# A change to a kernel

A Trainium2 kernel in raw Bass. Each change is traced through the code before it is run; then its result is given, and at the end why.

## The inputs

From the reference program:

~~~python
D_MODEL = 1024
BATCH = 1
SEQ = 512
DEPTH = 1
D_MIX = D_MODEL
D_A = D_MIX // 2
A_GROUPS = 4
A_DH = D_A // A_GROUPS
A_CHUNK = 128
D_B = D_MIX - D_A
B_HEADS = 8
B_DH = D_B // B_HEADS
B_BLOCK = 256
B_TOPK = 3
B_QCHUNK = 64
D_IN_PROJ = 2 * D_A + 3 * D_B
D_PLE = 256
N_GROUPS = 4
EXP_PER_GROUP = 8
N_EXPERTS = N_GROUPS * EXP_PER_GROUP
D_FF_EXP = 256
TOP_K_EXP = 2
MOE_TCHUNK = 2048
EPS = 1e-6
NEG = -1e30
kernel_name = "hymba_gmlp_moba_hiermoe_block"
_drawn_inputs = setup_inputs
def setup_inputs(seed: int = 0) -> dict:
    key = jax.random.key(seed)
    ks = jax.random.split(key, 24)
    f = jnp.float32
    nrm = lambda k, shape, s: jax.random.normal(k, shape, f) * s
    gain = lambda k, shape: 1.0 + 0.05 * jax.random.normal(k, shape, f)
    L = DEPTH
    return {
        "x": jax.random.normal(ks[0], (BATCH, SEQ, D_MODEL), f),
        "p": jax.random.normal(ks[1], (DEPTH, BATCH, SEQ, D_PLE), f),
        "g_mix": gain(ks[2], (L, D_MODEL)),
        "w_in": nrm(ks[3], (L, D_MODEL, D_IN_PROJ), D_MODEL ** -0.5),
        "g_v_a": gain(ks[4], (L, D_A)),
        "w_s": nrm(ks[5], (L, A_GROUPS, A_CHUNK, A_CHUNK), A_CHUNK ** -0.5),
        "b_s": 1.0 + 0.1 * jax.random.normal(ks[6], (L, A_GROUPS, A_CHUNK), f),
        "g_q": gain(ks[7], (L, B_DH)),
        "g_k": gain(ks[8], (L, B_DH)),
        "g_out_a": gain(ks[9], (L, D_A)),
        "g_out_b": gain(ks[10], (L, D_B)),
        "w_out": nrm(ks[11], (L, D_MIX, D_MODEL), D_MIX ** -0.5),
        "g_ffn": gain(ks[12], (L, D_MODEL)),
        "w_group": nrm(ks[13], (L, D_MODEL, N_GROUPS), D_MODEL ** -0.5),
        "w_expert": nrm(ks[14], (L, D_MODEL, N_EXPERTS), D_MODEL ** -0.5),
        "w_gate_e": nrm(ks[15], (L, N_EXPERTS, D_MODEL, D_FF_EXP), D_MODEL ** -0.5),
        "w_up_e": nrm(ks[16], (L, N_EXPERTS, D_MODEL, D_FF_EXP), D_MODEL ** -0.5),
        "w_down_e": nrm(ks[17], (L, N_EXPERTS, D_FF_EXP, D_MODEL), D_FF_EXP ** -0.5),
        "g_ple": gain(ks[18], (L, D_MODEL)),
        "w_ple": nrm(ks[19], (L, D_PLE, D_MODEL), D_PLE ** -0.5),
        "w_ple_gate": nrm(ks[20], (L, D_MODEL, D_MODEL), D_MODEL ** -0.5),
    }
def setup_inputs(seed=0):
    import zlib
    import numpy as np
    out = dict(_drawn_inputs(seed))
    spreads = {}
    factors = {'g_ple': 8.0}
    for name, (base, spread) in spreads.items():
        noise = np.random.default_rng([zlib.crc32(name.encode()), seed]).standard_normal(out[name].shape)
        drawn = base * np.exp(spread * noise) if base else spread * noise
        out[name] = __import__('jax').numpy.asarray(drawn.astype(out[name].dtype))
    for name, factor in factors.items():
        out[name] = (out[name] * factor).astype(out[name].dtype)
    return out
~~~

## The kernel

This version passes the check below. Parts that the changes do not touch are left out, as marked.

~~~python
import concourse.bass as bass
from concourse import mybir
from contextlib import ExitStack
F32 = mybir.dt.float32
BF16 = mybir.dt.bfloat16
I32 = mybir.dt.int32
U32 = mybir.dt.uint32
ALU = mybir.AluOpType
ACT = mybir.ActivationFunctionType
AX = mybir.AxisListType
P = 128
S = 512
D = 1024
NT = S // P
KD = D // P
DA = 512
GA = 4
H, DH = 8, 64
E, FF = 32, 256
NG, EPG = 4, 8
BLK = 64
RING = 6
NPAIR = E // 2
PAIRS = 2 * S
NR = NPAIR + (PAIRS - 1) // BLK + 2
N_SMALL = 13
EPS = 1e-6
NEG = -1e30
BIG = 3e38
MAGIC = float(0x5F3759DF)
def hybrid_layer(nc, x, p, g_mix, w_in, g_v_a, w_s, b_s, g_q, g_k, g_out_a, g_out_b, w_out, g_ffn,
                 w_group, w_expert, w_gate_e, w_up_e, w_down_e, g_ple, w_ple, w_ple_gate, out):
    x_v = x[0].rearrange("(t p) d -> t p d", p=P)
    out_v = out[0].rearrange("(t p) d -> t p d", p=P)
# ... lines 35 to 37 left out
    wple_v = w_ple[0].rearrange("(k p) n -> p k n", p=P)
    wpg_v = w_ple_gate[0].rearrange("(p k) n -> p (k n)", k=KD)
    gate_v = w_gate_e[0].rearrange("e (p k) f -> e p (k f)", k=KD)
    up_v = w_up_e[0].rearrange("e (p k) f -> e p (k f)", k=KD)
    down_v = w_down_e[0].rearrange("e (c p) d -> e p c d", p=P)
    hn_dram = nc.dram_tensor("hn_rows", [S, D], F32, kind="Internal").ap()
    y_dram = nc.dram_tensor("y_rows", [PAIRS, D], F32, kind="Internal").ap()
    y_v = y_dram.rearrange("(k t p) d -> t p k d", k=2, p=P)
    ctx = ExitStack()
    with ctx:
        def sb(name, shape, dt=F32):
            return ctx.enter_context(nc.sbuf_tensor(name, shape, dt))
        def sem(name):
            return ctx.enter_context(nc.semaphore(name))
        h = sb("h", [P, NT, D])
        mem = sb("mem", [P, 3 * 12288 + 8960])
        slots = [mem[:, n * 6144:(n + 1) * 6144].rearrange("p (a b) -> p a b", a=3) for n in range(RING)]
        a1 = mem[:, 12288:24576]
        a2 = mem[:, 24576:36864]
        work = mem[:, 36864:]
        xnT = a1[:, 0:4096].rearrange("p (k t) -> p k t", k=KD)
        qTz = a1[:, 0:4096].rearrange("p (h t) -> p h t", h=H)
# ... lines 60 to 62 left out
        hnT = a1[:, 8192:12288].rearrange("p (k t) -> p k t", k=KD)
        win = a2[:, 0:8192].rearrange("p (b k n) -> p b k n", b=2, k=KD)
        wout = a2[:, 0:8192].rearrange("p (k n) -> p k n", k=KD)
        kT = a2[:, 8192:10240].rearrange("p (j t) -> p j t", j=4)
        v_b = a2[:, 10240:12288].rearrange("p (t n) -> p t n", t=NT)
        wple = a2[:, 8192:10240].rearrange("p (k n) -> p k n", k=2)
        p_sb = a2[:, 10240:11264].rearrange("p (t n) -> p t n", t=NT)
        pT = a2[:, 11264:12288].rearrange("p (k t) -> p k t", k=2)
        chunks = (u_a, v_a, q_b, k_b, v_b)
        yT = work[:, 0:4096].rearrange("p (k t) -> p k t", k=8)
        pW = work[:, 0:4096].rearrange("p (t n) -> p t n", t=NT)
        probs = work[:, 4096:6144].rearrange("p (i k) -> p i k", i=NT)
        PT = work[:, 6144:8704].rearrange("p (b c q) -> p b c q", b=2, c=10)
        xs = work[:, 6144:8192].rearrange("p (b d) -> p b d", b=2)
        junk = work[:, 5120:6144]
        sqs = work[:, 4096:4608]
        wsT = work[:, 4608:5120].rearrange("p (g t) -> p g t", g=GA)
        wsb = work[:, 8192:8704].rearrange("p (g s) -> p g s", g=GA)
        xg = work[:, 4096:5120]
        xgT = work[:, 5120:6144].rearrange("p (k s) -> p k s", k=KD)
        ysb = work[:, 6144:7168]
        sil = work[:, 8192:8448].rearrange("p (b f) -> p b f", b=2)
        act = work[:, 8448:8704].rearrange("p (b f) -> p b f", b=2)
        aT = work[:, 8704:8960].rearrange("p (b f) -> p b f", b=2)
        wpg = a1[:, 0:8192].rearrange("p (k n) -> p k n", k=KD)
        yg = [a2[:, b * 2048:(b + 1) * 2048].rearrange("p (k d) -> p k d", k=2) for b in range(2)]
        hpT = a2[:, 4096:6144].rearrange("p (b k t) -> p b k t", b=2, k=KD)
        sg = a2[:, 6144:7168].rearrange("p (b n) -> p b n", b=2)
        gva = sb("gva", [P, DA])
        ident = sb("ident", [P, P])
# ... lines 93 to 103 left out
        ssn = sb("ssn", [P, 3, 32])
        rsn = sb("rsn", [P, 3, 32])
        ssab = sb("ssab", [P, 2, NT])
        rsab = sb("rsab", [P, 2, NT])
        rt = sb("rt", [P, 32])
        mx = sb("mx", [P, H * NT])
        nmx = sb("nmx", [P, H * NT])
        rsum = sb("rsum", [P, H * NT])
        rrec = sb("rrec", [P, H * NT])
        scratch = a2[:, 0:4096]
        used = [0]
        def tmp(*shape, rows=P, dt=F32):
            n, at = 1, used[0]
            for d in shape:
                n *= d
            used[0] += n
            assert used[0] <= 4096
            v = scratch[0:rows, at:at + n]
            if dt is not F32:
                v = v.bitcast(dt)
            names = "abc"[:len(shape)]
            return v.rearrange(f"p ({' '.join(names)}) -> p {' '.join(names)}", **dict(zip(names, shape)))
        lgT = tmp(S, rows=NG + E)
        lg = tmp(NT, NG + E)
        r4 = tmp(NT, 4)
        oh_g = tmp(NT, NG)
# ... lines 130 to 140 left out
        chunks_of = tmp(E)
        nr = tmp(NPAIR)
        incl = tmp(NPAIR)
        base = tmp(NPAIR)
        z0 = tmp(E)
        Ri = tmp(NT, E, dt=I32)
# ... lines 147 to 152 left out
        ohs = tmp(2 * NT, P)
        ohb = tmp(2 * NT, NR)
        tbl = tmp(NR)
        tb2 = tmp(NR)
        regf = tmp(49)
        Mb = sb("Mb", [P, NT, E], BF16)
        cw = sb("cw", [P, 2, NT])
        gidx = sb("gidx", [P, NR], U32)
        sidx = sb("sidx", [P, NR], U32)
        gcol = sb("gcol", [P, 1], U32)
        scol = sb("scol", [P, 1], U32)
        regs = sb("regs", [P, 49], I32)
        rowv = sb("rowv", [P, 2, NT])
        n64 = sb("n64", [P, EPG])
        odd64 = sb("odd64", [P, NPAIR, 2])
        first = sb("first", [P, EPG])
        slf = sb("slf", [P, P])
        ps = [ctx.enter_context(nc.psum_tensor(f"ps{i}", [P, 512], F32)) for i in range(8)]
# ... lines 171 to 175 left out
        ld_ple = sem("ld_ple")
        ld_gu = [sem(f"ld_gu{b}") for b in range(RING)]
        ld_down = [sem(f"ld_down{b}") for b in range(RING)]
        ld_wpg = sem("ld_wpg")
        ld_xg = sem("ld_xg")
        ld_yg = [sem(f"ld_yg{b}") for b in range(2)]
        st_hn = [sem(f"st_hn{b}") for b in range(2)]
        st_y = sem("st_y")
        st_out = sem("st_out")
# ... lines 185 to 216 left out
        sb_read = sem("sb_read")
        wo_done = sem("wo_done")
        h_ready = sem("h_ready")
        lgt_done = sem("lgt_done")
# ... lines 221 to 230 left out
        pp_ready = sem("pp_ready")
        pw_done = sem("pw_done")
        pw_ready = sem("pw_ready")
        xgt_done = sem("xgt_done")
        xgt_ready = sem("xgt_ready")
        gu_done = sem("gu_done")
        sil_ready = sem("sil_ready")
        act_ready = sem("act_ready")
        at_done = sem("at_done")
        at_ready = sem("at_ready")
        block_done = sem("block_done")
        ysb_ready = sem("ysb_ready")
        h2_ready = sem("h2_ready")
        pg_done = sem("pg_done")
        sg_ready = sem("sg_ready")
        sg_used = sem("sg_used")
        out_ready = sem("out_ready")
        dve_step = sem("dve_step")
        pool_step = sem("pool_step")
        column_ready = sem("column_ready")
        ORDER = [2, 3, 1, 4, 0]
        block = ctx.enter_context(nc.Block())
        @block.sync
        def _(sp):
            def load_expert(slot, gate, up, down):
                sp.dma_start(slots[slot][:, 0], gate).then_inc(ld_gu[slot], 16)
                sp.dma_start(slots[slot][:, 1], up).then_inc(ld_gu[slot], 16)
                sp.dma_start(slots[slot][:, 2].rearrange("p (c d) -> p c d", c=2), down).then_inc(ld_down[slot], 16)
            def load_static(e):
                load_expert(e % RING, gate_v[e], up_v[e], down_v[e])
            def load_at(slot, e):
                load_expert(slot, gate_v[bass.ds(e, 1)].rearrange("a p n -> p (a n)"),
                            up_v[bass.ds(e, 1)].rearrange("a p n -> p (a n)"),
                            down_v[bass.ds(e, 1)].rearrange("a p c d -> p (a c) d"))
            for t in range(NT):
                sp.dma_start(h[:, t], x_v[t]).then_inc(ld_x[t], 16)
            for n in range(2):
                sp.dma_start(win[:, n], win_v[:, :, ORDER[n] * 512:ORDER[n] * 512 + 512]).then_inc(ld_win[n], 16)
            load_static(0)
            load_static(1)
            for n in range(2, 5):
                sp.wait_ge(proj_done, NT * (n - 1))
                sp.dma_start(win[:, n % 2], win_v[:, :, ORDER[n] * 512:ORDER[n] * 512 + 512])\
                    .then_inc(ld_win[n % 2], 16)
            for b, n in ((1, 3), (0, 4)):
                sp.wait_ge(proj_done, NT * (n + 1))
                sp.dma_start(wout[:, 4 * b:4 * b + 4], wout_v[:, 4 * b:4 * b + 4]).then_inc(ld_wout[b], 16)
            sp.wait_ge(pv_done, H)
            sp.dma_start(wple, wple_v).then_inc(ld_ple, 16)
            sp.dma_start(p_sb, p_v).then_inc(ld_ple, 16)
            sp.wait_ge(yat_done, NT)
            load_static(2)
            for t in range(NT):
                sp.wait_ge(xs_ready[1], t + 1)
                sp.dma_start(hn_dram[t * P:t * P + P], xs[:, t % 2]).then_inc(st_hn[t % 2], 16)
            sp.wait_ge(lgt_done, 1)
            load_static(3)
            sp.wait_ge(idx_ready, 1)
            load_static(4)
            sp.wait_ge(pw_done, 2 * NT)
            load_static(5)
            with sp.Fori(0, 4) as i:
                for s in range(3):
                    used_at = sp.value_load(regs[0:1, bass.ds(3 * i + (NPAIR + s), 1)], min_val=2, max_val=2 * NR)
                    sp.wait_ge(block_done, used_at + 2)
                    for w in range(2):
                        sp.wait_ge(ld_gu[(2 * s + w - 1) % RING], 32 * i + (64 if s + w else 32))
                        load_at(2 * s + w, 6 * i + (6 + 2 * s + w))
            for q in (NPAIR - 4, NPAIR - 3):
                used_at = sp.value_load(regs[0:1, NPAIR + q:NPAIR + q + 1], min_val=2, max_val=2 * NR)
                sp.wait_ge(block_done, used_at + 2)
                if q == NPAIR - 4:
                    for w in range(2):
                        sp.wait_ge(ld_gu[(E - 3 + w) % RING], 32 * ((E - 3 + w) // RING + 1))
                        load_static(E - 2 + w)
                else:
                    sp.dma_start(wpg, wpg_v.rearrange("p (k n) -> p k n", k=KD)).then_inc(ld_wpg, 16)
            rounds = sp.value_load(regs[0:1, 48:49], min_val=NPAIR, max_val=NR - 2)
            sp.wait_ge(st_y, 16 * rounds)
            for t in range(NT):
                if t >= 2:
                    sp.wait_ge(h2_ready, 2 * (t - 1))
                sp.dma_start(yg[t % 2], y_v[t]).then_inc(ld_yg[t % 2], 16)
            for t in range(NT):
                sp.wait_ge(out_ready, t + 1)
                sp.dma_start(out_v[t], h[:, t]).then_inc(st_out, 16)
            sp.wait_ge(st_out, 16 * NT)
        @block.gpsimd
        def _(pool):
            steps = [0]
            def link(ins):
                steps[0] += 1
                ins.then_inc(pool_step, 1)
                pool.wait_ge(pool_step, steps[0])
            link(pool.memset(ident[:, :], 0.0))
            link(pool.affine_select(out=ident[:, :], in_=ident[:, :], compare_op=ALU.not_equal, fill=1.0, base=0,
                                    pattern=[[-1, P]], channel_multiplier=1))
            link(pool.memset(causal[:, :], 0.0))
            link(pool.affine_select(out=causal[:, :], in_=causal[:, :], compare_op=ALU.is_ge, fill=NEG, base=0,
                                    pattern=[[-1, P]], channel_multiplier=1))
            link(pool.memset(ones_b[:, :], 1.0))
            link(pool.affine_select(out=earlier[:, :], in_=ones_b[:, :], compare_op=ALU.is_gt, fill=0.0, base=0,
                                    pattern=[[1, P]], channel_multiplier=-1))
            for dst, pattern, first_value, mult in ((rowv, [[S, 2], [P, NT]], 1, 1), (n64, [[BLK, EPG]], 0, 0),
                                                    (odd64, [[0, NPAIR], [BLK, 2]], 0, 0),
                                                    (first, [[-1, EPG]], EPG, 0), (slf, [[1, P]], 0, 0)):
                link(pool.iota(dst[:], pattern=pattern, base=first_value, channel_multiplier=mult,
                               allow_small_or_imprecise_dtypes=True))
            pool.memset(ones1[:, :], 1.0).then_inc(consts, 1)
            pool.wait_ge(ws_ready, 1)
            pool.affine_select(out=wsT, in_=wsT, compare_op=ALU.is_ge, fill=0.0, base=0,
                               pattern=[[0, GA], [1, P]], channel_multiplier=-1).then_inc(ws_ready, 1)
            pool.wait_ge(ws_ready, 2)
            pool.wait_ge(proj_done, 5 * NT)
            pool.memset(qTz[64:128].rearrange("p (j b) t -> p j b t", b=2)[:, :, 0], 0.0).then_inc(qz_zero, 1)
            pool.wait_ge(qz_zero, 1)
            pool.memset(qTz[0:64].rearrange("p (j b) t -> p j b t", b=2)[:, :, 1], 0.0).then_inc(qz_zero, 1)
            pool.wait_ge(idx_ready, 1)
            for b in range(2):
                pool.wait_ge(st_hn[b], 32)
            rounds = pool.value_load(regs[0:1, 48:49], min_val=NPAIR, max_val=NR - 2)
            pool.indirect_dma_start(out=xg, out_offset=None, in_=hn_dram,
                                    in_offset=bass.IndirectOffsetOnAxis(ap=gidx[:, 0:1], axis=0)).then_inc(ld_xg, 16)
            pool.wait_ge(xgt_done, 2)
            pool.indirect_dma_start(out=xg, out_offset=None, in_=hn_dram,
                                    in_offset=bass.IndirectOffsetOnAxis(ap=gidx[:, 1:2], axis=0)).then_inc(ld_xg, 16)
            with pool.Fori(0, rounds) as r:
                pool.wait_ge(xgt_done, 2 * r + 4)
                pool.tensor_copy(gcol[:, :], gidx[:, bass.ds(r + 2, 1)]).then_inc(column_ready, 1)
                pool.wait_ge(column_ready, 1)
                pool.sem_clear(column_ready)
                pool.indirect_dma_start(out=xg, out_offset=None, in_=hn_dram,
                                        in_offset=bass.IndirectOffsetOnAxis(ap=gcol[:, :], axis=0))\
                    .then_inc(ld_xg, 16)
                pool.wait_ge(ysb_ready, 2 * r + 4)
                pool.tensor_copy(scol[:, :], sidx[:, bass.ds(r, 1)]).then_inc(column_ready, 1)
                pool.wait_ge(column_ready, 1)
                pool.sem_clear(column_ready)
                pool.indirect_dma_start(out=y_dram, out_offset=bass.IndirectOffsetOnAxis(ap=scol[:, :], axis=0),
                                        in_=ysb, in_offset=None, bounds_check=PAIRS - 1, oob_is_err=False)\
                    .then_inc(st_y, 16)
        @block.tensor
        def _(pe):
            mm = nc.tensor.matmul
            def transposes_of_tile(k, t, bank=None):
                pe.wait_ge(xs_ready[k], t + 1)
                back = 2 if k == 0 else 1
                if t >= back:
                    pe.wait_ge(nT_ready[k], t - back + 1)
                rows = xs[:, t % 2].rearrange("p (a k) -> p k a", k=KD)
                bank = 2 * (t % 2) if k == 0 else 4
                for j in range(KD):
                    last = nc.tensor.transpose(ps[bank + j // 4][:, j % 4 * P:j % 4 * P + P], rows[:, j], ident[:, :])
                last.then_inc(xt_done[k], 1)
            pe.wait_ge(consts, 1)
            def project(n, t):
                m = n * NT + t
                if n == 0:
                    pe.wait_ge(nT_ready[0], t + 1)
                if t == 0 or n == 0:
                    pe.wait_ge(ld_win[n % 2], 16 * (n // 2 + 1))
                if m >= 2:
                    pe.wait_ge(proj_ev, m - 1)
                for k in range(KD):
                    last = mm(ps[4 + m % 2][:, :], xnT[:, k, t * P:t * P + P], win[:, n % 2, k],
                              start=(k == 0), stop=(k == KD - 1))
                last.then_inc(proj_done, 1)
# ... lines 398 to 430 left out
            def scores(hh, i):
                n = hh * NT + i
                if hh:
                    pe.wait_ge(exp_done, n - NT + 1)
                mm(ps[i][:, 0:(i + 1) * P], qTz[:, hh, i * P:i * P + P], kT[:, hh // 2, 0:(i + 1) * P],
                   start=True, stop=True).then_inc(s_done, 1)
# ... lines 437 to 475 left out
            def squares_of_y_b():
                pe.wait_ge(ysq_ready, 4)
                for t in range(NT):
                    for j in range(4):
                        last = mm(ps[6][:, t:t + 1], ysq[:, j, t * P:t * P + P], ones1[:, :],
                                  start=(j == 0), stop=(j == 3))
                last.then_inc(sb_done, 1)
# ... lines 483 to 485 left out
            def output_rows(t):
                for half in range(2):
                    n = 2 * t + half
                    if n >= 2:
                        pe.wait_ge(h_ready, n - 1)
                    if n == 0:
                        pe.wait_ge(exp_done, H * NT)
                    for w in range(2):
                        for k in range(4):
                            last = mm(ps[2 * (n % 2) + w][:, :], yT[:, 4 * w + k, t * P:t * P + P],
                                      wout[:, 4 * w + k, half * 512:half * 512 + 512], start=(k == 0), stop=(k == 3))
                    last.then_inc(wo_done, 1)
            pe.wait_ge(yb_ready, 4)
            for t in range(NT):
                output_rows(t)
                if t == 0:
                    squares_of_y_b()
                else:
                    transposes_of_tile(1, t - 1)
            pe.wait_ge(ld_ple, 32)
            def embedding(t):
                pe.wait_ge(pp_ready, t + 1)
                for half in range(2):
                    n = 2 * t + half
                    if n >= 2:
                        pe.wait_ge(pw_ready, n - 1)
                    for k in range(2):
                        last = mm(ps[n % 2][:, :], pT[:, k, t * P:t * P + P], wple[:, k, half * 512:half * 512 + 512],
                                  start=(k == 0), stop=(k == 1))
                    last.then_inc(pw_done, 1)
            for t in range(NT):
                if t:
# ... lines 518 to 532 left out
            pe.wait_ge(h_ready, 2 * NT)
            embedding(0)
            pe.wait_ge(mb_ready, 1)
            for t in range(NT):
                for t2 in range(t + 1):
                    mm(ps[5][:, t * E:t * E + E], (earlier if t2 == t else ones_b)[:, :], Mb[:, t2],
                       start=(t2 == 0), stop=(t2 == t))
            for t2 in range(NT):
                last = mm(ps[5][:, NT * E:NT * E + E], ones_b[:, :], Mb[:, t2], start=(t2 == 0), stop=(t2 == NT - 1))
            last.then_inc(rank_done, 1)
            embedding(1)
            pe.wait_ge(oh_ready, 1)
            for n in range(2 * NT):
                last = mm(ps[6][:, 0:NR], ohs[:, n], ohb[:, n],
                          start=(n == 0), stop=(n == 2 * NT - 1))
            last.then_inc(idx_done, 1)
            embedding(2)
            embedding(3)
            pe.wait_ge(idx_ready, 1)
            def transpose_half(half, n):
                rows = xg.rearrange("p (a k) -> p k a", k=KD)
                pe.wait_ge(ld_xg, n)
                for k in range(4):
                    last = nc.tensor.transpose(ps[6 + half][:, k * P:k * P + P], rows[:, 4 * half + k], ident[:, :])
                last.then_inc(xgt_done, 1)
            def expert_round(n, pair, loaded):
                pe.wait_ge(xgt_ready, n + 2)
                for s in range(2):
                    w = slots[2 * pair + s]
                    pe.wait_ge(ld_gu[2 * pair + s], 32 * loaded)
                    pe.wait_ge(act_ready, n + (s + 1))
                    for k in range(KD):
                        for c in range(2):
                            last = mm(ps[s][64 * c:64 * c + 64, 0:256], xgT[:, k, s * BLK:s * BLK + BLK],
                                      w[:, 0:2, k * FF + c * P:k * FF + c * P + P], start=(k == 0), stop=(k == KD - 1))
                    last.then_inc(gu_done, 1)
                for s in range(2):
                    w = slots[2 * pair + s]
                    pe.wait_ge(act_ready, n + (s + 3))
                    nc.tensor.transpose(ps[4][:, s * P:s * P + P], act[:, s], ident[:, :]).then_inc(at_done, 1)
                    transpose_half(s, 8 * n + 32)
                    pe.wait_ge(ld_down[2 * pair + s], 16 * loaded)
                    pe.wait_ge(at_ready, n + (s + 1))
                    pe.wait_ge(ysb_ready, n + (s + 1))
                    for c in range(2):
                        for half in range(2):
                            last = mm(ps[2 + s][64 * half:64 * half + 64, :], aT[:, s, c * 64:c * 64 + 64],
                                      w[:, 2, c * D + half * 512:c * D + half * 512 + 512],
                                      start=(c == 0), stop=(c == 1))
                    last.then_inc(block_done, 1)
            def pair_rounds(q, pair, loaded):
                rounds = pe.value_load(regs[0:1, bass.ds(q, 1)], min_val=1, max_val=S // BLK)
                before = pe.value_load(regs[0:1, bass.ds(q + 2 * NPAIR, 1)], min_val=0, max_val=2 * NR)
                with pe.Fori(0, rounds) as k:
                    expert_round(before + 2 * k, pair, loaded)
            pe.sem_inc(at_done, 2)
            pe.sem_inc(block_done, 2)
            pe.wait_ge(pw_ready, 2 * NT)
            for half in range(2):
                transpose_half(half, 16)
            with pe.Fori(0, NPAIR // 3) as i:
                for s in range(3):
                    pair_rounds(3 * i + s, s, i + 1)
            pair_rounds(NPAIR - 1, 0, NPAIR // 3 + 1)
            pe.wait_ge(ld_wpg, 16)
            for t in range(NT):
                transposes_of_tile(2, t)
                for half in range(2):
                    n = 2 * t + half
                    if half == 0:
                        pe.wait_ge(nT_ready[2], t + 1)
                    if n >= 2:
                        pe.wait_ge(sg_ready, n - 1)
                    for k in range(KD):
                        last = mm(ps[n % 2][:, :], hpT[:, t % 2, k], wpg[:, k, half * 512:half * 512 + 512],
                                  start=(k == 0), stop=(k == KD - 1))
                    last.then_inc(pg_done, 1)
        @block.scalar
        def _(act_e):
            e_ = nc.scalar
            def squares(k, t):
                e_.activation(junk, h[:, t], ACT.Square, accum_out=ss3[:, k, t:t + 1]).then_inc(sq_done[k], 1)
                act_e.wait_ge(sq_done[k], t + 1)
            small = [(wsb, w_s[0].rearrange("g t s -> t g s")),
# ... lines 617 to 627 left out
                     (wr[:, :, NG:], w_expert[0].rearrange("(p k) n -> p k n", k=KD))]
            assert len(small) == N_SMALL
            act_e.dma_start(g3[:, 0], g_mix[0].rearrange("(p k) -> p k", k=KD)).then_inc(ld_gain, 16)
            for t in range(NT):
# ... lines 632 to 635 left out
            for n, c in enumerate(ORDER):
                for t in range(NT):
                    m = n * NT + t
                    act_e.wait_ge(proj_done, m + 1)
                    e_.activation(chunks[c][:, t], ps[4 + m % 2][:, :], ACT.Gelu_apprx_tanh if c < 2 else ACT.Copy)\
                        .then_inc(proj_ev, 1)
            for t in range(NT):
# ... lines 643 to 650 left out
            def exps(hh, i):
                n = hh * NT + i
                act_e.wait_ge(nmx_ready, n + 1)
                e_.activation(probs[:, i, 0:(i + 1) * P], ps[i][:, 0:(i + 1) * P], ACT.Exp, bias=nmx[:, n:n + 1],
                              scale=DH ** -0.5, accum_out=rsum[:, n:n + 1]).then_inc(exp_done, 1)
# ... lines 656 to 682 left out
            act_e.wait_ge(ex_in, 1)
            e_.activation(lg[:, :, 0:NG], lg[:, :, 0:NG], ACT.Exp).then_inc(ex_out, 1)
            act_e.wait_ge(ex_in, 2)
            e_.activation(m12[:, 2], m12[:, 1], ACT.Exp).then_inc(ex_out, 1)
            for n in range(2 * NT):
                act_e.wait_ge(pw_done, n + 1)
                e_.activation(pW[:, n // 2, n % 2 * 512:n % 2 * 512 + 512], ps[n % 2][:, :], ACT.Copy)\
                    .then_inc(pw_ready, 1)
            act_e.wait_ge(idx_ready, 1)
            rounds = act_e.value_load(regs[0:1, 48:49], min_val=NPAIR, max_val=NR - 2)
            act_e.sem_inc(ysb_ready, 2)
            def round_of_blocks(r, first):
                for s in range(2):
                    act_e.wait_ge(gu_done, 2 * r + (s + 1))
                    act_e.wait_ge(act_ready, 2 * r + (s + 1))
                    e_.activation(sil[:, s], ps[s][:, 0:P], ACT.Silu).then_inc(sil_ready, 1)
                for s in range(2):
                    act_e.wait_ge(block_done, 2 * r + (s + 3))
                    if s == 0 and not first:
                        act_e.wait_ge(st_y, 16 * r)
                    for half in range(2):
                        ins = e_.activation(ysb[s * BLK:s * BLK + BLK, half * 512:half * 512 + 512],
                                            ps[2 + s][64 * half:64 * half + 64, :], ACT.Copy)
                    ins.then_inc(ysb_ready, 1)
            round_of_blocks(0, True)
            with act_e.Fori(1, rounds) as r:
                round_of_blocks(r, False)
            def sigmoids(t):
                for half in range(2):
                    n = 2 * t + half
                    act_e.wait_ge(pg_done, n + 1)
                    if n >= 2:
                        act_e.wait_ge(sg_used, n - 1)
                    e_.activation(sg[:, n % 2], ps[n % 2][:, :], ACT.Sigmoid).then_inc(sg_ready, 1)
# ... lines 717 to 723 left out
        def _(dve):
            v = nc.vector
            steps = [0]
            def link(ins):
                steps[0] += 1
                ins.then_inc(dve_step, 1)
                dve.wait_ge(dve_step, steps[0])
            def rsqrt(dst, m, n, width):
                t = rt[:, 0:width]
                link(v.tensor_scalar(m, m, 1.0 / n, EPS, ALU.mult, ALU.add))
                link(v.tensor_scalar(dst.bitcast(I32), m.bitcast(I32), 1, None, ALU.logical_shift_right))
                link(v.tensor_scalar(dst.bitcast(I32), dst.bitcast(I32), -1.0, MAGIC, ALU.mult, ALU.add))
                for _ in range(3):
                    link(v.tensor_tensor(t, dst, dst, ALU.mult))
                    link(v.scalar_tensor_tensor(out=t, in0=t, scalar=-0.5, in1=m, op0=ALU.mult, op1=ALU.mult))
                    link(v.scalar_tensor_tensor(out=dst, in0=t, scalar=1.5, in1=dst, op0=ALU.add, op1=ALU.mult))
            def scaled_rows(k, t):
                dve.wait_ge(sq_done[k], t + 1)
                rsqrt(rs[:, k, t:t + 1], ss3[:, k, t:t + 1], D, 1)
                if t >= 2:
                    dve.wait_ge(xt_done[k], t - 1)
                    if k == 1:
                        dve.wait_ge(st_hn[t % 2], 16)
                v.tensor_scalar(xs[:, t % 2], h[:, t], rs[:, k, t:t + 1], None, ALU.mult).then_inc(xs_ready[k], 1)
            def normed(k, t, dst):
                dve.wait_ge(xt_done[k], t + 1)
                bank = 2 * (t % 2) if k == 0 else 4
                for b in range(2):
                    ins = v.tensor_tensor(dst[:, 4 * b:4 * b + 4],
                                          ps[bank + b][:, :].rearrange("p (k t) -> p k t", k=4),
                                          g3[:, k, 4 * b:4 * b + 4].unsqueeze(2).broadcast_to([P, 4, P]), ALU.mult)
                ins.then_inc(nT_ready[k], 1)
            dve.sem_inc(act_ready, 2)
            dve.wait_ge(ld_gain, 16)
            scaled_rows(0, 0)
# ... lines 759 to 764 left out
            for n, c in enumerate(ORDER[0:3]):
# ... lines 766 to 773 left out
                for t in range(NT):
                    a = chunks[c][:, t].rearrange("p (a b) -> p a b", b=w)
                    ins = v.tensor_tensor(a, a, rsn[:, n, t * m:t * m + m].unsqueeze(2).broadcast_to([P, m, w]), ALU.mult)
                    if n < 2:
                        ins.then_inc(qk_ready, 1)
                    else:
                        link(ins)
                        v.tensor_tensor(v_a[:, t], v_a[:, t], gva[:, :], ALU.mult).then_inc(v_ready, 1)
# ... lines 782 to 796 left out
            def row_max(hh, i):
                n = hh * NT + i
                dve.wait_ge(s_done, n + 1)
                diag = ps[i][:, i * P:i * P + P]
                link(v.tensor_tensor(diag, diag, causal[:, :], ALU.add))
                link(v.tensor_reduce(mx[:, n:n + 1], ps[i][:, 0:(i + 1) * P], axis=AX.X, op=ALU.max))
                v.tensor_scalar(nmx[:, n:n + 1], mx[:, n:n + 1], -DH ** -0.5, None, ALU.mult).then_inc(nmx_ready, 1)
# ... lines 804 to 831 left out
            for t in range(NT):
                for half in range(2):
                    n = 2 * t + half
                    dve.wait_ge(wo_done, n + 1)
                    cols = h[:, t, half * 512:half * 512 + 512]
                    link(v.tensor_tensor(cols, cols, ps[2 * (n % 2)][:, :], ALU.add))
                    v.scalar_tensor_tensor(out=cols, in0=ps[2 * (n % 2) + 1][:, :], scalar=rsab[:, 1, t:t + 1], in1=cols,
                                           op0=ALU.mult, op1=ALU.add).then_inc(h_ready, 1)
                scaled_rows(1, t)
                if t:
                    normed(1, t - 1, hnT[:, :, (t - 1) * P:t * P])
            normed(1, NT - 1, hnT[:, :, (NT - 1) * P:NT * P])
            dve.wait_ge(lg_done, 1)
            link(v.tensor_copy(lg[:, :, :], ps[4][:, 0:NT * (NG + E)].rearrange("p (t n) -> p t n", t=NT)))
            def col(a):
                return a.unsqueeze(2)
            def one_hot_of_max(dst, src, top, n):
                link(v.tensor_reduce(top, src, axis=AX.X, op=ALU.max))
                link(v.tensor_tensor(dst, src, col(top).broadcast_to([P, NT, n]), ALU.is_equal))
                link(v.tensor_tensor(dst, dst, first[:, 0:n].unsqueeze(1).broadcast_to([P, NT, n]), ALU.mult))
                link(v.tensor_reduce(r4[:, :, 3], dst, axis=AX.X, op=ALU.max))
                link(v.tensor_tensor(dst, dst, col(r4[:, :, 3]).broadcast_to([P, NT, n]), ALU.is_equal))
# ... lines 854 to 889 left out
            link(v.scalar_tensor_tensor(out=z0[:, :].rearrange("p (q b) -> p q b", b=2),
                                        in0=base[:, :].unsqueeze(2).broadcast_to([P, NPAIR, 2]), scalar=float(P),
                                        in1=odd64[:, :, :], op0=ALU.mult, op1=ALU.add))
            link(v.tensor_scalar(Fi[:, :, :], Ri[:, :, :], 6, None, ALU.logical_shift_right))
            link(v.tensor_scalar(Ri[:, :, :], Ri[:, :, :], BLK - 1, None, ALU.bitwise_and))
            link(v.scalar_tensor_tensor(out=r32[:, :, :], in0=Fi[:, :, :], scalar=float(P), in1=Ri[:, :, :],
                                        op0=ALU.mult, op1=ALU.add))
# ... lines 897 to 904 left out
            link(v.tensor_copy(rowf[:, :], posi[:, :, :].rearrange("p k t -> p (k t)")))
            link(v.tensor_tensor(ohb[:, :, :], slf[:, 0:NR].unsqueeze(1).broadcast_to([P, 2 * NT, NR]),
                                 rndf[:, :].unsqueeze(2).broadcast_to([P, 2 * NT, NR]), ALU.is_equal))
            link(v.tensor_tensor(ohb[:, :, :], ohb[:, :, :], rowv[:, :, :].rearrange("p k t -> p (k t)").unsqueeze(2)
                                 .broadcast_to([P, 2 * NT, NR]), ALU.mult))
            v.tensor_tensor(ohs[:, :, :], slf[:, :].unsqueeze(1).broadcast_to([P, 2 * NT, P]),
                            rowf[:, :].unsqueeze(2).broadcast_to([P, 2 * NT, P]), ALU.is_equal).then_inc(oh_ready, 1)
            link(v.tensor_copy(regf[:, 0:NPAIR], nr[:, :]))
            link(v.tensor_scalar(regf[:, NPAIR:2 * NPAIR], incl[:, :], 2.0, None, ALU.mult))
            link(v.tensor_scalar(regf[:, 2 * NPAIR:3 * NPAIR], base[:, :], 2.0, None, ALU.mult))
            link(v.tensor_copy(regf[:, 48:49], incl[:, NPAIR - 1:NPAIR]))
            link(v.tensor_copy(regs[:, :], regf[:, :]))
            dve.wait_ge(idx_done, 1)
            link(v.tensor_scalar(tbl[:, :], ps[6][:, 0:NR], -1.0, 0.0, ALU.add, ALU.max))
            link(v.tensor_scalar(tb2[:, :], ps[6][:, 0:NR], float(S), float(-S), ALU.is_gt, ALU.mult))
            link(v.tensor_tensor(gidx[:, :], tbl[:, :], tb2[:, :], ALU.add))
            link(v.tensor_scalar(tb2[:, :], ps[6][:, 0:NR], 0.0, float(4 * PAIRS), ALU.is_equal, ALU.mult))
            v.tensor_tensor(sidx[:, :], tbl[:, :], tb2[:, :], ALU.add).then_inc(idx_ready, 1)
            dve.wait_ge(idx_ready, 1)
            rounds = dve.value_load(regs[0:1, 48:49], min_val=NPAIR, max_val=NR - 2)
            def xgt_copy(m, half):
                dve.wait_ge(xgt_done, m)
                v.tensor_tensor(xgT[:, 4 * half:4 * half + 4], ps[6 + half][:, :].rearrange("p (k s) -> p k s", k=4),
                                g3[:, 1, 4 * half:4 * half + 4].unsqueeze(2).broadcast_to([P, 4, P]), ALU.mult)\
                    .then_inc(xgt_ready, 1)
            for half in range(2):
                xgt_copy(half + 1, half)
            with dve.Fori(0, rounds) as r:
                for s in range(2):
                    dve.wait_ge(sil_ready, 2 * r + (s + 1))
                    dve.wait_ge(at_done, 2 * r + (s + 1))
                    v.tensor_tensor(act[:, s], sil[:, s], ps[s][:, P:2 * P], ALU.mult).then_inc(act_ready, 1)
                for s in range(2):
                    dve.wait_ge(at_done, 2 * r + (s + 3))
                    dve.wait_ge(block_done, 2 * r + (s + 1))
                    v.tensor_copy(aT[:, s], ps[4][:, s * P:s * P + P]).then_inc(at_ready, 1)
                    xgt_copy(2 * r + (s + 3), s)
            def combine(t):
                dve.wait_ge(ld_yg[t % 2], 16 * (t // 2 + 1))
                for k in range(2):
                    v.scalar_tensor_tensor(out=h[:, t], in0=yg[t % 2][:, k], scalar=cw[:, k, t:t + 1], in1=h[:, t],
                                           op0=ALU.mult, op1=ALU.add).then_inc(h2_ready, 1)
                    dve.wait_ge(h2_ready, 2 * t + k + 1)
            def finish(t):
                for half in range(2):
                    n = 2 * t + half
                    dve.wait_ge(sg_ready, n + 1)
                    c = slice(half * 512, half * 512 + 512)
                    v.tensor_tensor(pW[:, t, c], pW[:, t, c], sg[:, n % 2], ALU.mult).then_inc(sg_used, 1)
                    dve.wait_ge(sg_used, n + 1)
                    last = v.tensor_tensor(h[:, t, c], h[:, t, c], pW[:, t, c], ALU.add)
                    if half == 0:
                        link(last)
                last.then_inc(out_ready, 1)
# ... lines 959 to 965 left out
_INS = ["x", "p", "g_mix", "w_in", "g_v_a", "w_s", "b_s", "g_q", "g_k", "g_out_a", "g_out_b", "w_out", "g_ffn",
        "w_group", "w_expert", "w_gate_e", "w_up_e", "w_down_e", "g_ple", "w_ple", "w_ple_gate"]
def kernel(**inputs):
    import numpy as np
    import concourse.bacc as bacc
    from concourse.bass_utils import run_bass_kernel_spmd
    nc = bacc.Bacc("TRN2", target_bir_lowering=False, num_devices=1)
    arrays, args = {}, []
    for name in _INS:
        a = np.ascontiguousarray(inputs[name])
        arrays[f"in_{name}"] = a
        args.append(nc.dram_tensor(f"in_{name}", a.shape, mybir.dt.from_np(a.dtype), kind="ExternalInput").ap())
    out = nc.dram_tensor("out_h", (1, S, D), F32, kind="ExternalOutput").ap()
# ... lines 979 to 982 left out
~~~

## The check

Each version is built for the chip and then run in the instruction-level simulator with its race detector on. The run must end, and the outputs must be finite and agree with the reference within bounds. A version can fail by a data race, a semaphore race, a deadlock, NaN or inf, wrong values, a read of memory that it has not written, or a refusal by the build. The simulator fills memory that was never written with NaN and refuses most reads of bytes that still belong to an earlier tile. The race detector takes semaphore waits and drains, with what follows from them, as order. Queue order serves between TensorE's matmuls and transposes, except in the row-tile case below; on another engine it does not order a compute instruction's write after an earlier compute instruction's read, whatever the distance. It also counts as data races, when nothing orders them, two engines on one PSUM bank and 32-partition quadrant, reads included; two matmuls from different row tiles of one tiling mode into one bank and quadrant; and two Pool instructions in which different Q7 cores both read or both write the same 16 partitions, the cores being counted from each operand's start partition. A wait on an engine's compute instruction covers its earlier compute instructions. Most reads of SBUF or PSUM bytes last written under another tensor's name are refused, padding included.

## Change 1, to the kernel above

~~~diff
--- before.py
+++ after.py
@@ -22,7 +22,7 @@
 RING = 6
 NPAIR = E // 2
 PAIRS = 2 * S
-NR = NPAIR + (PAIRS - 1) // BLK + 2
+NR = NPAIR + (PAIRS - 1) // BLK + 1
 N_SMALL = 13
 EPS = 1e-6
 NEG = -1e30
@@ -110,14 +110,14 @@
         nmx = sb("nmx", [P, H * NT])
         rsum = sb("rsum", [P, H * NT])
         rrec = sb("rrec", [P, H * NT])
-        scratch = a2[:, 0:4096]
+        scratch = work[:, 5120:8960]
         used = [0]
         def tmp(*shape, rows=P, dt=F32):
             n, at = 1, used[0]
             for d in shape:
                 n *= d
             used[0] += n
-            assert used[0] <= 4096
+            assert used[0] <= 3840
             v = scratch[0:rows, at:at + n]
             if dt is not F32:
                 v = v.bitcast(dt)
@@ -252,16 +252,30 @@
         block = ctx.enter_context(nc.Block())
         @block.sync
         def _(sp):
-            def load_expert(slot, gate, up, down):
+            def load_gate(slot, gate):
                 sp.dma_start(slots[slot][:, 0], gate).then_inc(ld_gu[slot], 16)
+            def load_up(slot, up):
                 sp.dma_start(slots[slot][:, 1], up).then_inc(ld_gu[slot], 16)
+            def load_down(slot, down):
                 sp.dma_start(slots[slot][:, 2].rearrange("p (c d) -> p c d", c=2), down).then_inc(ld_down[slot], 16)
             def load_static(e):
-                load_expert(e % RING, gate_v[e], up_v[e], down_v[e])
-            def load_at(slot, e):
-                load_expert(slot, gate_v[bass.ds(e, 1)].rearrange("a p n -> p (a n)"),
-                            up_v[bass.ds(e, 1)].rearrange("a p n -> p (a n)"),
-                            down_v[bass.ds(e, 1)].rearrange("a p c d -> p (a c) d"))
+                load_gate(e % RING, gate_v[e])
+                load_up(e % RING, up_v[e])
+                load_down(e % RING, down_v[e])
+            def refill(pair, q, e, turn):
+                ends = sp.value_load(regs[0:1, bass.ds(q + NPAIR, 1)], min_val=2, max_val=2 * NR)
+                before = (2 * pair - 1) % RING
+                turn_before = turn if pair == 0 else turn + 1
+                for s in range(2):
+                    sp.wait_ge(gu_done, ends + (s + 1))
+                    if s == 0:
+                        sp.wait_ge(ld_gu[before], 32 * turn_before)
+                    load_gate(2 * pair + s, gate_v[bass.ds(e + s, 1)].rearrange("a p n -> p (a n)"))
+                    load_up(2 * pair + s, up_v[bass.ds(e + s, 1)].rearrange("a p n -> p (a n)"))
+                sp.wait_ge(ld_gu[2 * pair], 32 * turn + 32)
+                for s in range(2):
+                    sp.wait_ge(block_done, ends + (s + 1))
+                    load_down(2 * pair + s, down_v[bass.ds(e + s, 1)].rearrange("a p c d -> p (a c) d"))
             for t in range(NT):
                 sp.dma_start(h[:, t], x_v[t]).then_inc(ld_x[t], 16)
             for n in range(2):
@@ -280,32 +294,32 @@
             sp.dma_start(p_sb, p_v).then_inc(ld_ple, 16)
             sp.wait_ge(yat_done, NT)
             load_static(2)
+            load_gate(3, gate_v[3])
             for t in range(NT):
                 sp.wait_ge(xs_ready[1], t + 1)
                 sp.dma_start(hn_dram[t * P:t * P + P], xs[:, t % 2]).then_inc(st_hn[t % 2], 16)
+            sp.wait_ge(wo_done, 2 * NT)
+            load_static(4)
+            load_gate(5, gate_v[5])
             sp.wait_ge(lgt_done, 1)
-            load_static(3)
+            load_up(3, up_v[3])
+            load_down(3, down_v[3])
+            sp.wait_ge(pw_done, 2 * NT)
+            sp.wait_ge(ld_xg, 16)
+            load_up(5, up_v[5])
+            load_down(5, down_v[5])
             sp.wait_ge(idx_ready, 1)
-            load_static(4)
-            sp.wait_ge(pw_done, 2 * NT)
-            load_static(5)
             with sp.Fori(0, 4) as i:
-                for s in range(3):
-                    used_at = sp.value_load(regs[0:1, bass.ds(3 * i + (NPAIR + s), 1)], min_val=2, max_val=2 * NR)
-                    sp.wait_ge(block_done, used_at + 2)
-                    for w in range(2):
-                        sp.wait_ge(ld_gu[(2 * s + w - 1) % RING], 32 * i + (64 if s + w else 32))
-                        load_at(2 * s + w, 6 * i + (6 + 2 * s + w))
-            for q in (NPAIR - 4, NPAIR - 3):
-                used_at = sp.value_load(regs[0:1, NPAIR + q:NPAIR + q + 1], min_val=2, max_val=2 * NR)
-                sp.wait_ge(block_done, used_at + 2)
-                if q == NPAIR - 4:
-                    for w in range(2):
-                        sp.wait_ge(ld_gu[(E - 3 + w) % RING], 32 * ((E - 3 + w) // RING + 1))
-                        load_static(E - 2 + w)
-                else:
-                    sp.dma_start(wpg, wpg_v.rearrange("p (k n) -> p k n", k=KD)).then_inc(ld_wpg, 16)
-            rounds = sp.value_load(regs[0:1, 48:49], min_val=NPAIR, max_val=NR - 2)
+                for pair in range(3):
+                    refill(pair, 3 * i + pair, 6 * i + (6 + 2 * pair), i + 1)
+            refill(0, NPAIR - 4, E - 2, NPAIR // 3)
+            ends = sp.value_load(regs[0:1, 2 * NPAIR - 3:2 * NPAIR - 2], min_val=2, max_val=2 * NR)
+            sp.wait_ge(block_done, ends + 2)
+            wpg_kn = wpg_v.rearrange("p (k n) -> p k n", k=KD)
+            for half in range(2):
+                c = slice(half * 512, half * 512 + 512)
+                sp.dma_start(wpg[:, :, c], wpg_kn[:, :, c]).then_inc(ld_wpg, 16)
+            rounds = sp.value_load(regs[0:1, 48:49], min_val=NPAIR, max_val=NR - 1)
             sp.wait_ge(st_y, 16 * rounds)
             for t in range(NT):
                 if t >= 2:
@@ -348,20 +362,21 @@
             pool.wait_ge(idx_ready, 1)
             for b in range(2):
                 pool.wait_ge(st_hn[b], 32)
-            rounds = pool.value_load(regs[0:1, 48:49], min_val=NPAIR, max_val=NR - 2)
+            rounds = pool.value_load(regs[0:1, 48:49], min_val=NPAIR, max_val=NR - 1)
             pool.indirect_dma_start(out=xg, out_offset=None, in_=hn_dram,
                                     in_offset=bass.IndirectOffsetOnAxis(ap=gidx[:, 0:1], axis=0)).then_inc(ld_xg, 16)
             pool.wait_ge(xgt_done, 2)
             pool.indirect_dma_start(out=xg, out_offset=None, in_=hn_dram,
                                     in_offset=bass.IndirectOffsetOnAxis(ap=gidx[:, 1:2], axis=0)).then_inc(ld_xg, 16)
-            with pool.Fori(0, rounds) as r:
-                pool.wait_ge(xgt_done, 2 * r + 4)
-                pool.tensor_copy(gcol[:, :], gidx[:, bass.ds(r + 2, 1)]).then_inc(column_ready, 1)
+            def gather(r):
+                pool.wait_ge(xgt_done, 2 * r)
+                pool.tensor_copy(gcol[:, :], gidx[:, bass.ds(r, 1)]).then_inc(column_ready, 1)
                 pool.wait_ge(column_ready, 1)
                 pool.sem_clear(column_ready)
                 pool.indirect_dma_start(out=xg, out_offset=None, in_=hn_dram,
                                         in_offset=bass.IndirectOffsetOnAxis(ap=gcol[:, :], axis=0))\
                     .then_inc(ld_xg, 16)
+            def scatter(r):
                 pool.wait_ge(ysb_ready, 2 * r + 4)
                 pool.tensor_copy(scol[:, :], sidx[:, bass.ds(r, 1)]).then_inc(column_ready, 1)
                 pool.wait_ge(column_ready, 1)
@@ -369,6 +384,10 @@
                 pool.indirect_dma_start(out=y_dram, out_offset=bass.IndirectOffsetOnAxis(ap=scol[:, :], axis=0),
                                         in_=ysb, in_offset=None, bounds_check=PAIRS - 1, oob_is_err=False)\
                     .then_inc(st_y, 16)
+            with pool.Fori(0, rounds - 1) as r:
+                gather(r + 2)
+                scatter(r)
+            scatter(rounds - 1)
         @block.tensor
         def _(pe):
             mm = nc.tensor.matmul
@@ -541,12 +560,12 @@
                 last = mm(ps[5][:, NT * E:NT * E + E], ones_b[:, :], Mb[:, t2], start=(t2 == 0), stop=(t2 == NT - 1))
             last.then_inc(rank_done, 1)
             embedding(1)
+            embedding(2)
             pe.wait_ge(oh_ready, 1)
             for n in range(2 * NT):
                 last = mm(ps[6][:, 0:NR], ohs[:, n], ohb[:, n],
                           start=(n == 0), stop=(n == 2 * NT - 1))
             last.then_inc(idx_done, 1)
-            embedding(2)
             embedding(3)
             pe.wait_ge(idx_ready, 1)
             def transpose_half(half, n):
@@ -585,6 +604,7 @@
                 before = pe.value_load(regs[0:1, bass.ds(q + 2 * NPAIR, 1)], min_val=0, max_val=2 * NR)
                 with pe.Fori(0, rounds) as k:
                     expert_round(before + 2 * k, pair, loaded)
+            pe.sem_inc(gu_done, 2)
             pe.sem_inc(at_done, 2)
             pe.sem_inc(block_done, 2)
             pe.wait_ge(pw_ready, 2 * NT)
@@ -594,7 +614,7 @@
                 for s in range(3):
                     pair_rounds(3 * i + s, s, i + 1)
             pair_rounds(NPAIR - 1, 0, NPAIR // 3 + 1)
-            pe.wait_ge(ld_wpg, 16)
+            pe.wait_ge(ld_wpg, 32)
             for t in range(NT):
                 transposes_of_tile(2, t)
                 for half in range(2):
@@ -689,11 +709,11 @@
                 e_.activation(pW[:, n // 2, n % 2 * 512:n % 2 * 512 + 512], ps[n % 2][:, :], ACT.Copy)\
                     .then_inc(pw_ready, 1)
             act_e.wait_ge(idx_ready, 1)
-            rounds = act_e.value_load(regs[0:1, 48:49], min_val=NPAIR, max_val=NR - 2)
+            rounds = act_e.value_load(regs[0:1, 48:49], min_val=NPAIR, max_val=NR - 1)
             act_e.sem_inc(ysb_ready, 2)
             def round_of_blocks(r, first):
                 for s in range(2):
-                    act_e.wait_ge(gu_done, 2 * r + (s + 1))
+                    act_e.wait_ge(gu_done, 2 * r + (s + 3))
                     act_e.wait_ge(act_ready, 2 * r + (s + 1))
                     e_.activation(sil[:, s], ps[s][:, 0:P], ACT.Silu).then_inc(sil_ready, 1)
                 for s in range(2):
@@ -921,7 +941,7 @@
             link(v.tensor_scalar(tb2[:, :], ps[6][:, 0:NR], 0.0, float(4 * PAIRS), ALU.is_equal, ALU.mult))
             v.tensor_tensor(sidx[:, :], tbl[:, :], tb2[:, :], ALU.add).then_inc(idx_ready, 1)
             dve.wait_ge(idx_ready, 1)
-            rounds = dve.value_load(regs[0:1, 48:49], min_val=NPAIR, max_val=NR - 2)
+            rounds = dve.value_load(regs[0:1, 48:49], min_val=NPAIR, max_val=NR - 1)
             def xgt_copy(m, half):
                 dve.wait_ge(xgt_done, m)
                 v.tensor_tensor(xgT[:, 4 * half:4 * half + 4], ps[6 + half][:, :].rearrange("p (k s) -> p k s", k=4),
~~~

### Trace

1. Hunks in order.
 - `NR` drops from 33 to 32. It sizes `gidx`, `sidx`, `ohb`, `tbl`, `tb2`.
 - `scratch` moves from `a2[:, 0:4096]` to `work[:, 5120:8960]`, with the cap at 3840.
 - SP: loads split into gate, up and down; new `refill` using `gu_done`, `ld_gu`, `block_done`.
 - SP: earlier loads of slots 3, 4, 5; new waits on `wo_done` and `ld_xg`.
 - SP: `wpg` in two halves; `max_val=NR - 1` on four engines.
 - Pool: `gather`/`scatter`, loop to `rounds - 1` and a final scatter.
 - PE: `embedding(2)` ahead of the index matmuls; `gu_done` seeded with 2; `ld_wpg` wait 32. ACT: `gu_done` wait raised by 2.

2. `NR`. Old value: 16 + 1023//64 + 2 = 16 + 15 + 2 = 33. New: 32. The most rounds is 16 + 15 = 31 = `NR - 1`. `gather(r + 2)` runs with r up to rounds - 2 = 29, so it reads column 31, inside 32. `scatter(rounds - 1)` reads at most column 30. An empty column has PSUM value 0, so `tbl` is max(-1, 0) = 0, a legal row. The bounds hold.

3. Gather count. Two gathers precede the loop and the loop makes rounds - 1, so `ld_xg` ends at 16(rounds + 1). PE waits `8 * n + 32` with n = 2r: 32 at r = 0, and 16(rounds + 1) at r = rounds - 1. `gather(2)` waits `xgt_done` 4, which is two halves before the loop plus two in round 0, as before. The scatter waits `ysb_ready` 2r + 4 against a seed of 2 plus 2 per round; for the last r this is 2·rounds + 2, the final count. The counts agree.

4. `gu_done`. `pe.sem_inc(gu_done, 2)` precedes all rounds. After R rounds it stands at 2R + 2. `ends` is `2.0 * incl` = 2R. `ends + 1` is met by slot s = 0 of the pair's last round, `ends + 2` by s = 1, so gate and up are free when overwritten. ACT's 2r + s + 3 matches: at r = 0, s = 0 it needs 3. Down waits `block_done` at `ends + (s + 1)`, seeded by 2, after the last read of `w[:, 2...]`. Closed.

5. `refill` trips.
 - i = 0, pair 0: q = 0, e = 6, turn 1, `before` = 5, wait 32, the first load of slot 5.
 - Pair 1: `before` = 1, wait 64; slot 1 was just refilled once.
 - i = 3, pair 2: q = 11, e = 28, turn 4, `before` = 3, wait 160, loads 1 + 4.
 - Final `refill(0, 12, 30, 5)`: slot 5 at 160, then `ld_gu[0]` at 192, which is also PE's `32 * loaded` with loaded 6.

 Pair 13 uses slots 2 and 3, and `wpg` is `a1[0:8192]`, inside them. SP waits `block_done` at `ends + 2` for q = 13. PE waits 32 for the two halves. No gap here.

6. Early loads.
 - Slot 4 is `a2[0:6144]` and gate 5 is `a2[6144:8192]`; both lay under `wout`, whose last reads raise `wo_done` to 8. The moved scratch no longer sits there.
 - Up and down of slot 5, `a2[8192:12288]`, lie on `wple`, `p_sb`, `pT`; `pw_done` 8 follows the last embedding.
 - Up and down of slot 3 lie on `hnT`, read before `lgt_done`.
 - Gate 3 is `a1[6144:8192]`. What lived there is in left-out lines 60 to 62, so it is not judged.

7. Can the new `ld_xg` wait deadlock? `ld_xg` 16 needs Pool past `idx_ready` and `st_hn` at 32. The stores stand earlier on SP, and `idx_ready` needs `idx_done` from PE, which waits on nothing from the later SP lines. `embedding(2)` needs `pw_ready` 4 at most; ACT supplies it from `pw_done` without `idx_ready`. `pp_ready`'s writer is left out, but no printed DVE line after `idx_done` raises it. No cycle is seen.

8. The moved scratch: what else uses `work[:, 5120:8960]`? `junk` is 5120:6144, `xs` is 6144:8192, `xgT` 5120:6144, `ysb` 6144:7168, `sil`, `act`, `aT` 8192:8960. `sil`, `act`, `aT`, `xgT` and `ysb` are first written after `idx_ready`, which follows DVE's last scratch access. `junk` for k = 1 is finished before `scaled_rows(1, t)`, and thus before the logits. That leaves `xs`.

9. Which scratch tensors fall on `xs`? `xs` buffer 0 is scratch offset 1024:2048, buffer 1 is 2048:3072. Printed sizes before `ohs`: 512 + 144 + 16 + 16 + 32 + 16 + 16 + 16 + 32 + 128 = 928. The left-out declarations can move that up. `ohs` takes 8·128 = 1024 words and `ohb` 8·32 = 256. `ohs` starts at 928 or later. With the cap of 3840, and `ohb`, `tbl`, `tb2`, `regf` (256 + 32 + 32 + 49 = 369) after it, `ohs` must end at or below 3471, so it starts at or below 2447. Every start from 928 to 2447 makes `ohs` intersect 1024:3072. An overlap with `xs` is therefore forced by the printed sizes.

10. Who still reads `xs` then? SP: `sp.dma_start(hn_dram[t * P:t * P + P], xs[:, t % 2]).then_inc(st_hn[t % 2], 16)`. For t = 2 and 3 these raise `st_hn[0]` and `st_hn[1]` from 16 to 32. DVE's printed wait is `dve.wait_ge(st_hn[t % 2], 16)`, made at t = 2 and 3, and it covers only tiles 0 and 1. The wait at 32 is Pool's, `pool.wait_ge(st_hn[b], 32)`, after `pool.wait_ge(idx_ready, 1)`.

11. Could another chain order the store before DVE's `v.tensor_tensor(ohs[:, :, :], ...)`? DVE passes `lg_done`, whose PE chain covers the PE transposes of `xs`, not the DMA's read. `ex_out` is raised by ACT, and `rank_done` by PE behind `mb_ready`. None of the printed increments follows a completed store. `idx_ready` comes after the `ohs` write, so Pool's wait is too late. SP's own later lines wait on `wo_done` and `lgt_done`, not on `st_hn`. The Trainium skill's DMA page makes only the full semaphore increment show that a DMA's data has landed, so issuing the store long before proves nothing.

12. Could the old code have held such a wait in DVE lines 854 to 904? Those lines are partly left out. The old scratch lay in `a2`, apart from `xs`. The later `work` overwriters such as `ysb` are ordered by Pool's wait through `ld_xg`. Nothing printed calls for one, and the diff adds none.

13. Weighing. Loops, counts, slot reuse and bounds agree. What stands out is the scratch over `xs`: the stores of tiles 2 and 3 read `work[:, 6144:8192]` while DVE's router temporaries, `ohs` for certain, write there, and DVE has no printed wait at 32 that would order them. Since the detector judges by order, the gap does not depend on how soon the stores finish in practice. The forecast is a data race between the `hn_dram` store and a DVE scratch write.

Verdict before the run: it fails with a data race (chance of passing: 10 in 100).

### Result

The version failed with a data race.

~~~text
RaceCondition: Single-core race (core 0)
WRITE(mem) without proper synchronization with prior op READ(mem) that updates st_hn0 to 32, but this WRITE only waited on st_hn0 >= 16. The prior op is SDMA packets on HWDGE queue of SP (qSPDynamicHW) engines 0,1,2,3,4,5,6,7,8,9,10,11,12,13,14,15 (#25 on engine 0).
Prior Instruction I-87 :  SP DMACopy wait:S[xs_ready1]>=3 out=[dt.float32@hn_rows_set+262144:[[1024, 128], [1, 1024]]] in=[dt.float32@mem_set+43008:[[45824, 128], [1, 1024]]] queue=qSPDynamicHW mode=Copy oob_is_err=True cce_op=AluOpType.bypass single_packet=False ant_dge_precooked=True  update:S[st_hn0]+=16
Current Instruction I-3105 : DVE TensorReduce wait:S[dve_step]>=299 out=[dt.float32@mem_set+43056:[[45824, 128], [1, 4]]] in=[dt.float32@mem_set+42928:[[45824, 128], [8, 4], [1, 8]]] op=AluOpType.max axis=AxisListType.X  update:S[dve_step]++1
~~~

## Trying a fix

Step 10 found it. I-87 is the tile 2 store, reading `xs` buffer 0 at element 43008 and raising `st_hn0` to 32; I-3105 writes scratch at 43056, covered only to 16. DVE needs both semaphores at 32 before its first printed scratch write.

~~~diff
--- before.py
+++ after.py
@@ -863,4 +863,6 @@
             normed(1, NT - 1, hnT[:, :, (NT - 1) * P:NT * P])
             dve.wait_ge(lg_done, 1)
+            for b in range(2):
+                dve.wait_ge(st_hn[b], 32)
             link(v.tensor_copy(lg[:, :, :], ps[4][:, 0:NT * (NG + E)].rearrange("p (t n) -> p t n", t=NT)))
             def col(a):
~~~

Each `st_hn` semaphore receives two stores, so 32 covers all four, and every later DVE temporary follows both waits. SP issues those stores after `xs_ready[1]`, which DVE has raised four times by then, so no cycle is seen. No count or space total changes. The remaining risk is a second fault hidden by this one, in the early loads over left-out buffers or in the new refills, whose printed counts agree. Chance of passing: 87 in 100.

The patched version passed the check.

The run confirms that waiting for both stores closes the race, and it reported no second fault; the patched version was not run on a chip. The patch cures the fault and keeps the change, giving up the overlap of the stores with the first router steps. "before its first printed scratch write" is more than is needed: that write, `lg`, fills `work[:, 5632:5776]`, outside `xs`. The wait on `st_hn[1]` may also suffice alone: the tile 3 store follows the tile 2 store in the same rings, where a later packet's write comes after an earlier packet's read. No run tested the two waits apart.

## Why change 1 failed

An engine may overwrite the source of a DMA that SP issued only when a wait shows that the read is over: the full count of that DMA's semaphore shows it, or that of a later DMA in the same rings. A wait for an earlier store's count shows neither. The rule is the checker's, and the Trainium skill's DMA page agrees. Before the change scratch lay in `a2`, apart from `xs`, and Pool's wait ordered the later `ysb` writes through `ld_xg`. A chip could be harmed too, since a late store would put router values into `hn_dram`; not run.

The trace in hindsight. The forecast was right, by the real cause. Steps 9 to 11 decided it.

Step 8 is false in "That leaves `xs`": `probs` (4096:6144), `PT` (6144:8704) and `wsb` (8192:8704) also reach into the new scratch.

The other numbers recount: 928 printed words before `ohs`, 369 after it, start at most 2447. The reported write is an earlier temporary at scratch offset 1072, likely declared in left-out lines; the overlap of `ohs` also holds but was not reached.

Step 6 (gate 3 over unseen views) and step 7 (`pp_ready`) rested on left-out lines. The patched version keeps both and passes the simulator. The trace named no second fault, and the run showed none.

To carry over. When temporaries move onto a buffer that a DMA stores from, check that the first write on its bytes is ordered after the last store's read, by the writing engine's own wait or by a chain of semaphores from another engine's wait. A wait for an earlier reuse's value, or another engine's wait that comes after the write, does not do it.
